# A change to a kernel

A Trainium2 kernel in raw Bass. Each change is traced through the code before it is run; then its result is given, and at the end why.

## The inputs

From the reference program:

~~~python
D_MODEL = 1024
BATCH = 1
SEQ = 256
DEPTH = 2
N_MIXERS = 4
PLE_DIM = 256
ALPHA = (2 * DEPTH) ** 0.25
BETA_INIT = (8 * DEPTH) ** -0.25
LN_EPS = 1e-5
GM_CHUNK = 128
GM_WIDTH = 2 * D_MODEL
GM_GROUPS = 8
FOX_HEADS = 16
FOX_HEAD_DIM = D_MODEL // FOX_HEADS
FOX_BLOCK = 128
GDN_HEADS = 8
GDN_DK = 128
GDN_DV = 128
GDN_CONV = 4
GDN_CHUNK = 64
SSD_INNER = 2 * D_MODEL
SSD_HEAD_DIM = 64
SSD_HEADS = SSD_INNER // SSD_HEAD_DIM
SSD_GROUPS = 4
SSD_STATE = 128
SSD_CONV = 4
SSD_CHUNK = 64
D_FF = 3584
N_EXPERTS = 8
TOP_K = 2
N_LAYERS_PER_MIXER = tuple((DEPTH - m + N_MIXERS - 1) // N_MIXERS for m in range(N_MIXERS))
N_DENSE = (DEPTH + 1) // 2
N_MOE = DEPTH // 2
kernel_name = "hybrid_interleaved_gmlp_fox_gdn_ssd_moe"
~~~

The reference program's inputs, by name, type and shape:

~~~text
x: float32 [1, 256, 1024]
p: float32 [2, 1, 256, 256]
ln_g: float32 [2, 2, 1024]
ln_b: float32 [2, 2, 1024]
gm_w_in: float32 [1, 1024, 4096]
gm_b_in: float32 [1, 4096]
gm_ln_g: float32 [1, 2048]
gm_ln_b: float32 [1, 2048]
gm_w_s: float32 [1, 8, 128, 128]
gm_b_s: float32 [1, 8, 128]
gm_w_out: float32 [1, 2048, 1024]
fox_w_in: float32 [1, 1024, 3088]
fox_b_f: float32 [1, 16]
fox_w_out: float32 [1, 1024, 1024]
gdn_w_in: float32 [0, 1024, 4112]
gdn_conv_w: float32 [0, 4, 3072]
gdn_a_log: float32 [0, 8]
gdn_dt_bias: float32 [0, 8]
gdn_norm_g: float32 [0, 128]
gdn_w_out: float32 [0, 1024, 1024]
ssd_w_in: float32 [0, 1024, 5152]
ssd_conv_w: float32 [0, 4, 3072]
ssd_conv_b: float32 [0, 3072]
ssd_dt_bias: float32 [0, 32]
ssd_a_log: float32 [0, 32]
ssd_d: float32 [0, 32]
ssd_norm_g: float32 [0, 2048]
ssd_w_out: float32 [0, 2048, 1024]
ffn_w_gate: float32 [1, 1024, 3584]
ffn_w_up: float32 [1, 1024, 3584]
ffn_w_down: float32 [1, 3584, 1024]
moe_w_router: float32 [1, 1024, 8]
moe_w_gate: float32 [1, 8, 1024, 3584]
moe_w_up: float32 [1, 8, 1024, 3584]
moe_w_down: float32 [1, 8, 3584, 1024]
ple_w_gate: float32 [2, 1024, 1024]
ple_b_gate: float32 [2, 1024]
ple_w_proj: float32 [2, 256, 1024]
~~~

## The kernel

This version passes the check below. Parts that the changes do not touch are left out, as marked.

~~~python
from contextlib import ExitStack
import concourse.bass as bass
from concourse import mybir
F32 = mybir.dt.float32
F32R = mybir.dt.float32r
BF16 = mybir.dt.bfloat16
I32 = mybir.dt.int32
ALU = mybir.AluOpType
ACT = mybir.ActivationFunctionType
AX = mybir.AxisListType.X
P = 128
W = 512
RAW = 6
SPL = 3
RING = 16
PANEL = 1792
CAP = 96
# ... lines 18 to 21 left out
def build_trunk(nc, x, p, ln_g, ln_b, gm_w_in, gm_b_in, gm_ln_g, gm_ln_b, gm_w_s, gm_b_s, gm_w_out,
                fox_w_in, fox_b_f, fox_w_out, ffn_w_gate, ffn_w_up, ffn_w_down,
                moe_w_router, moe_w_gate, moe_w_up, moe_w_down, ple_w_gate, ple_b_gate, ple_w_proj, out):
    _, S, D = x.shape
# ... lines 26 to 28 left out
    KD = D // P
# ... lines 30 to 36 left out
    NE = moe_w_router.shape[2]
    NJ = F // W
    ALPHA = float((2 * DEPTH) ** 0.25)
    assert T == 2 and D == 2 * W and F % W == 0 and GW == 4 * W and GC * 2 == W and PD == 2 * P
    assert gm_w_s.shape[2] == P and S == 2 * P
# ... lines 42 to 51 left out
    G_PROJ = G_FOUT + D // (2 * P)
    G_MOE = G_PROJ + 1
    NPAN = F // PANEL
    QTR = PANEL // 4
    CH = PANEL // P
    SLOT = PANEL
    X_BLK = 24
    N_RING = NE * NPAN * X_BLK
    CYC = N_RING // RING
    ROUNDS = -(-S // CAP)
    NQ = CAP * 4
    assert N_RING % RING == 0 and F % PANEL == 0 and QTR == CH * G3 and RING * SLOT == (RAW + 2 * SPL + 2) * 4 * W
    assert ROUNDS * CAP >= S and CAP == 3 * G3
    BIG = NE - FEW
    assert CUT == 2 * G3
# ... lines 67 to 83 left out
    assert len(ORDER) == NE * NPAN and FINISHED[-1] == NE - 1
# ... lines 85 to 91 left out
    NGX = 2 + 2 * KD
# ... lines 93 to 110 left out
    def at(name, shape, dt, offset=None):
# ... lines 112 to 114 left out
        if offset is None:
# ... lines 116 to 122 left out
    ring, _ = at("ring", [P, RING, SLOT], F32, ring_at)
    raw_at = cursor[0]
    raw = keep("raw", [P, RAW, 4, W])
    split = keep("split", [P, SPL, 2, 4, W], F32R)
    split1, _ = at("split1", [P, SPL + 1, 2, 4, W], F32R, raw_at + (RAW - 2) * 4 * 4 * W)
# ... lines 128 to 140 left out
    assert nxt <= end_a
# ... lines 142 to 148 left out
    assert nxt <= end_a
    y_out, _ = at("y_out", [P, 2, 3 * 2 * P], F32, par_b_at)
    table = nc.dram_tensor("expert_rows", (TABLE + 1, D), F32)
# ... lines 152 to 195 left out
    assert iota_nxt[0] <= iota_at + 4 * P
# ... lines 197 to 212 left out
    assert w_nxt <= wf_at + 3 * 4 * KD * H
# ... lines 214 to 224 left out
    row_i = keep("row_i", [P, 2, T], I32)
    ph = (cursor[0] + LINE - 1) // LINE * LINE
    u, nxt = at("u", [P, T, GW], F32, ph)
    v, nxt = at("v", [P, T, GW], F32, nxt)
    ws_raw, _ = at("ws_raw", [P, GG, P], F32, ph)
    ws_t, end = at("ws_t", [P, GG, P], F32, nxt)
    acc, nxt = at("acc", [P, T, D], F32, ph)
    xh, _ = at("xh", [P, T, D], F32R, ph)
    bth, nxt = at("bth", [P, 4, S], F32R, nxt)
    btl, nxt = at("btl", [P, 4, S], F32R, nxt)
    ptl1, _ = at("ptl1", [P, PD // P, S], F32R, nxt + 4 * W)
    sg, nxt = at("sg", [P, T, W], F32, nxt)
    hb, nxt = at("hb", [P, T, W], F32, nxt)
    per_layer = nxt
    spare, _ = at("spare", [P, 2, 4, W], F32R, ph + 4 * T * D)
    assert ph + 4 * T * D + 4 * 8 * W == per_layer
    end = max(end, nxt)
    xt, nxt = at("xt", [P, 2, KD, NQ], F32, ph + 4 * T * D)
    rows_in, _ = at("rows_in", [P, 3, D], F32, ph + 4 * T * D)
    m_bt_last, y_nxt = at("m_bt_last", [P, 3, CH, G3], F32, ph + 4 * T * D + 4 * KD * NQ)
    y_last, y_nxt = at("y_last", [P, D], F32, y_nxt)
    assert y_nxt <= nxt
    m_sg, m_nxt = at("m_sg", [P, 3, QTR], F32, nxt)
    end = max(end, m_nxt)
    pn0, nxt = at("pn0", [P, T, PD], F32, per_layer)
    pth, nxt = at("pth", [P, PD // P, S], F32R, nxt)
    ptl, nxt = at("ptl", [P, PD // P, S], F32R, nxt)
    turned_hb, _ = at("turned_hb", [P, 4, S], F32, nxt)
    bth2, half_pp = at("bth2", [P, 4, S], F32R, nxt)
    btl2, _ = at("btl2", [P, 4, S], F32R, half_pp)
    pp0, nxt = at("pp0", [P, T, D], F32, nxt)
    end = max(end, nxt)
    sig = acc
    q_nat, nxt = at("q_nat", [P, T, H, FA], F32, ph)
    k_nat, nxt = at("k_nat", [P, T, H, FA], F32, nxt)
    v_nat, nxt = at("v_nat", [P, T, D], F32, nxt)
    qk_t, nxt = at("qk_t", [P, 2, 2 * S], F32, nxt)
    prob, nxt = at("prob", [P, 3, 3 * P], F32, nxt)
    prob_t, nxt = at("prob_t", [P, 2, 3 * P], F32, nxt)
    nmax = at("nmax", [P, 2, T], F32, nxt)[0]
    rsum = at("rsum", [P, 3, T], F32, nxt + 32)[0]
    rinv = at("rinv", [P, 3, T], F32, nxt + 64)[0]
    end = max(end, nxt + 96)
    assert end <= nc.sbuf_usable_end, (end, nc.sbuf_usable_end)
    ps = [nc.alloc_psum_tensor(f"ps{i}", [P, W], F32) for i in range(8)]
# ... lines 270 to 276 stand in the diff
                    gb=sem(f"gate_biased{i}"), gs=sem(f"gate_sigmoid{i}"))
               for i in range(2)]
    x_landed = [sem(f"x_landed{i}") for i in range(2 * T)]
    chunk_landed = [sem(f"chunk_landed{i}") for i in range(6)]
    chunk_hi = sem("chunk_hi")
    chunk_lo = sem("chunk_lo")
    ws_landed = sem("ws_landed")
    b_in_landed = [sem(f"b_in_landed{i}") for i in range(3)]
    bank_full = sem("bank_full")
    sum_read = sem("sum_read")
    gln_landed = sem("gln_landed")
    bs_landed = sem("bs_landed")
    ln0_landed = sem("ln0_landed")
    ln1_landed = sem("ln1_landed")
    pleb_landed = sem("pleb_landed")
    pn_landed = [sem("pn0_landed"), sem("pn1_landed")]
    wf_landed = sem("wf_landed")
    bf_landed = sem("bf_landed")
    wr_landed = sem("wr_landed")
    out_landed = sem("out_landed")
    const_step = sem("const_step")
    const_ready = sem("const_ready")
    ws_tp = sem("ws_tp")
    ws_copied = sem("ws_copied")
    ws_masked = sem("ws_masked")
    gm_biased = sem("gm_biased")
    gm_gelu = sem("gm_gelu")
    v_normed = sem("v_normed")
    sv_full = sem("sv_full")
    mixed = sem("mixed")
    acc_init = sem("acc_init")
    silu_done = sem("silu_done")
    hid_ready = sem("hid_ready")
    hb_turned = sem("hb_turned")
    hb_hi = sem("hb_hi")
    hb_lo = sem("hb_lo")
    down_hi = sem("down_hi")
    down_lo = sem("down_lo")
    spare_hi = sem("spare_hi")
    part_full = sem("part_full")
    part_added = sem("part_added")
    small_split = sem("small_split")
    small_full = sem("small_full")
    small_copied = sem("small_copied")
    f_full = sem("f_full")
    f_exp = sem("f_exp")
    f_abs = sem("f_abs")
    f_log = sem("f_log")
    f_logf = sem("f_logf")
    c_full = sem("c_full")
    qk_ready = sem("qk_ready")
    fin_copied = sem("fin_copied")
    at_qk = sem("at_qk")
    at_qkc = sem("at_qkc")
    at_log = sem("at_log")
    at_max = sem("at_max")
    at_exp = sem("at_exp")
    at_pt = sem("at_pt")
    at_ptc = sem("at_ptc")
    at_o = sem("at_o")
    at_norm = sem("at_norm")
    at_ohi = sem("at_ohi")
    at_olo = sem("at_olo")
    lg_full = sem("lg_full")
    gap_ready = sem("gap_ready")
    gap_exp = sem("gap_exp")
    mem_ready = sem("mem_ready")
    rank_full = sem("rank_full")
    placed = sem("placed")
    route_ready = sem("route_ready")
    xh_ready = sem("xh_ready")
    xl_ready = sem("xl_ready")
    sel_ready = sem("sel_ready")
    st_full = sem("st_full")
    st_copied = sem("st_copied")
    every_ready = sem("every_ready")
    gx_full = sem("gx_full")
# ... lines 354 to 359 stand in the diff
    zero_made = sem("zero_made")
    zero_stored = sem("zero_stored")
    rows_ready = sem("rows_ready")
    rows_landed = [sem(f"rows_landed{i}") for i in range(3)]
    rows_added = sem("rows_added")
    last_low = sem("last_low")
    last_high = sem("last_high")
    e_silu = sem("e_silu")
    e_hid = sem("e_hid")
    last_full = sem("last_full")
    last_gate = sem("last_gate")
    proj_copied = sem("proj_copied")
    dve_step = sem("dve_step")
    dve_step2 = sem("dve_step2")
    def cols(w, n0, half):
        return w[half * 4 * P:(half + 1) * 4 * P, bass.ds(n0, W)].rearrange("(c p) n -> p c n", p=P)
    def rows(w, k0):
        return w[bass.ds(k0, 2 * P), :].rearrange("(c p) n -> p c n", p=P)
    def flat(t):
        return t.rearrange("p (c t) n -> p c (t n)", c=2)
    def o_chunk(p, which):
        if p < KD // 2:
            return (oth, otl)[which][:, p, :]
        return (hth, htl)[which][:, p, :]
    H_NORM3 = 6 * T
    NB = NE * NPAN
    def gu_at(b):
        return X_BLK * b - 8 if b else 0
    def down_at(b):
        return X_BLK * b + 32 if b < NB - 1 else N_RING - 8
    def rows_used(c):
        return ((c + 1) * D - 1) // SLOT + 1
    def rows_freed(c):
        return (c + 1) * D // SLOT if c < CH - 1 else 8
    def last_slot(end):
        return (end - ring_at - 1) // (4 * SLOT)
    def used_last(end):
        return G_MOE + N_RING - RING + last_slot(end) + 1
    USED_MOE = G_MOE + N_RING
    USED_ALL = G_MOE + ROUNDS * N_RING
    RAW_END = [ring_at + (i + 1) * 4 * 4 * W for i in range(RAW)]
    SPLIT_END = [RAW_END[-1] + (i + 1) * 2 * 4 * 4 * W for i in range(SPL)]
    SPLIT1_END = [RAW_END[-1]] + SPLIT_END
    whole = ExitStack()
    block = whole.enter_context(nc.Block())
    @block.sync
    def _(sp):
        g = [0]
        def load(src, by_rows=False):
            n = g[0]
            g[0] += 1
            slot = n % RAW
            if n >= RAW:
                sp.wait_ge(streams[0]["lo"], n - RAW + 1)
            dst = flat(raw[:, slot]) if by_rows else raw[:, slot]
            sp.dma_start(dst, src).then_inc(raw_landed[slot], 16)
        for i, nb in enumerate(GIN_ORDER):
            for half in range(2):
                if i == 0:
                    for m in range(T):
                        part = slice(half * W, (half + 1) * W)
                        sp.dma_start(h[:, m, part], x[0, m * P:(m + 1) * P, part])\
                            .then_inc(x_landed[half * T + m], 16)
                if i == 0:
                    g[0] += 1
                    for c in range(4):
                        k = 4 * half + c
                        sp.dma_start(raw[:, half, c, :], gm_w_in[0, k * P:(k + 1) * P, nb * W:(nb + 1) * W])\
                            .then_inc(raw_landed[half] if c == 3 else chunk_landed[3 * half + c], 16)
                else:
                    load(cols(gm_w_in[0], nb * W, half))
        for k in range(GW // (2 * P)):
            load(rows(gm_w_out[0], k * 2 * P), True)
        def block_loads(first, g0, gate, up, j, skip=0):
            for n in range(skip, 4):
                wait_load(g0 + n, first + n, cols((gate, up)[n // 2], j * W, n % 2))
        def wait_load(gv, gs, src, by_rows=False):
            slot = gs % RAW
            sp.wait_ge(streams[0]["lo"], gv - RAW + 1)
            dst = flat(raw[:, slot]) if by_rows else raw[:, slot]
            sp.dma_start(dst, src).then_inc(raw_landed[slot], 16)
        def swiglu_loads(first, g0, gate, up, down, headed=False):
            block_loads(first, g0, gate, up, 0, 2 if headed else 0)
            with sp.Fori(1, NJ) as j:
                gj = sp.snap(g0 + 4 + (j - 1) * G_BLK)
                block_loads(first + 4, gj, gate, up, j)
                for k in range(2):
                    wait_load(gj + 4 + k, first + 8 + k, rows(down, (j - 1) * W + k * 2 * P), True)
            for k in range(2):
                n = G_BLK * NJ - 2 + k
                wait_load(g0 + n, first + n, rows(down, (NJ - 1) * W + k * 2 * P), True)
        swiglu_loads(G_FFN, G_FFN, ffn_w_gate[0], ffn_w_up[0], ffn_w_down[0])
        g[0] = G_PLE
        load(rows(ple_w_proj[0], 0), True)
        for nb in range(2):
            for half in range(2):
                load(cols(ple_w_gate[0], nb * W, half))
        for nb in range(N_FIN):
            for half in range(2):
                load(cols(fox_w_in[0], FIN_COLS[nb] * W, half))
        for k in range(D // (2 * P)):
            load(rows(fox_w_out[0], k * 2 * P), True)
        load(rows(ple_w_proj[1], 0), True)
        expert_of = {}
        def find_experts():
            for e in range(1, NE):
                expert_of[e] = sp.value_load(expert_i[0:1, e:e + 1], min_val=0, max_val=NE - 1)
        def expert_cols(w, e, j, k):
            part = w[0, 0:1] if e == 0 else w[0, bass.ds(expert_of[e], 1)]
            return part[:, k * P:(k + 1) * P, j * PANEL:(j + 1) * PANEL].rearrange("e p n -> p e n")
# ... lines 470 to 476 stand in the diff
                e, j = ORDER[b]
                for k in range(2 * KD):
# ... lines 479 to 487 stand in the diff
                    if start < RAW_END[g % RAW] and end > RAW_END[g % RAW] - 4 * 4 * W]
            if held:
                sp.wait_ge(streams[0]["lo"], max(held) + 1)
            held = [g for g in range(G_MOE - SPL, G_MOE)
                    if start < SPLIT_END[g % SPL] and end > SPLIT_END[g % SPL] - 2 * 4 * 4 * W]
            if held:
                sp.wait_ge(streams[0]["used"], max(held) + 1)
            if end > SPLIT_END[-1]:
                sp.wait_ge(lg_full, T)
# ... lines 497 to 504 stand in the diff
                find_experts()
        sp.wait_ge(route_ready, 1)
        with sp.If(sp.value_load(cnt_i[0:1, 0:1], min_val=0, max_val=S + CAP - CUT) > CAP):
# ... lines 508 to 520 stand in the diff
                for i in range(pieces):
                    sp.wait_ge(streams[1]["h"], 2 * T + 1 + 2 * m + nb + i)
                    part = slice(nb * W + i * (W // pieces), nb * W + (i + 1) * (W // pieces))
                    sp.dma_start(out[0, m * P:(m + 1) * P, part], h[:, m, part]).then_inc(out_landed, 16)
        sp.wait_ge(out_landed, 16 * (2 * T + 1))
    @block.gpsimd
    def _(pool):
        step = [0]
        def seq(ins):
            step[0] += 1
            ins.then_inc(const_step, 1)
            pool.wait_ge(const_step, step[0])
        def bcast(dst, src, s):
            pool.dma_start(dst, src.partition_broadcast(P)).then_inc(s, 16)
        seq(pool.memset(ident[:, :], 0.0))
        seq(pool.affine_select(out=ident[:, :], in_=ident[:, :], compare_op=ALU.not_equal, fill=1.0, base=0,
                               pattern=[[-1, P]], channel_multiplier=1))
        seq(pool.memset(ones[:, :], 1.0))
        seq(pool.affine_select(out=upper[:, :], in_=ones[:, :], compare_op=ALU.is_ge, fill=0.0, base=0,
                               pattern=[[1, P]], channel_multiplier=-1))
        seq(pool.memset(mask_f[:, :], 0.0))
        seq(pool.affine_select(out=mask_f[:, :], in_=mask_f[:, :], compare_op=ALU.is_ge, fill=-1e30, base=0,
                               pattern=[[-1, P]], channel_multiplier=1))
        seq(pool.tensor_copy(mask[:, :], mask_f[:, :]))
        seq(pool.tensor_copy(upper_b[:, :], upper[:, :]))
        seq(pool.tensor_copy(ones_b[:, :], ones[:, :]))
        seq(pool.tensor_copy(ident_b[:, :], ident[:, :]))
        seq(pool.iota(iota_i[:, :], pattern=[[1, P]], base=1, channel_multiplier=0))
        seq(pool.tensor_copy(iota[:, :], iota_i[:, :]))
        seq(pool.iota(prio_i[:, :], pattern=[[-1, NE]], base=NE, channel_multiplier=0))
        seq(pool.tensor_copy(prio[:, :], prio_i[:, :]))
        seq(pool.tensor_copy(tie[:, :], prio_i[:, :]))
        seq(pool.tensor_scalar(number[:, :], prio[:, :], -1.0, float(NE), ALU.mult, ALU.add))
        seq(pool.memset(tie[:, 0:1], float(16 * S)))
        seq(pool.memset(short_by[:, 0:BIG], 0.0))
        pool.memset(short_by[:, BIG:NE], float(CAP - CUT)).then_inc(const_ready, 1)
        pool.wait_ge(streams[0]["hi"], 1)
        bcast(b_in[:, GW:GW + W], gm_b_in[0, GW:GW + W], b_in_landed[0])
        pool.wait_ge(streams[0]["hi"], 2)
        pool.dma_start(ws_raw[:, :, :], gm_w_s[0].rearrange("g t s -> t g s")).then_inc(ws_landed, 16)
        pool.wait_ge(streams[0]["hi"], 3)
        bcast(b_in[:, GW + W:2 * GW], gm_b_in[0, GW + W:2 * GW], b_in_landed[1])
        pool.wait_ge(streams[0]["hi"], 5)
        bcast(b_in[:, 0:GW], gm_b_in[0, 0:GW], b_in_landed[2])
        for i, src in enumerate((gm_ln_g, gm_ln_b)):
            bcast(par_b[:, 2 * i:2 * i + 2, :].rearrange("p a d -> p (a d)"), src[0], gln_landed)
# ... lines 567 to 578 left out
                bcast(dst[:, 2 * n, :], ln_g[layer, n], s)
                bcast(dst[:, 2 * n + 1, :], ln_b[layer, n], s)
        pool.wait_ge(gm_biased, 2 * N_GIN)
        norms(ln0, 0, ln0_landed)
        pool.wait_ge(mixed, 2 * T * 2)
        norms(par_b, 1, ln1_landed)
        def gate_rest(n):
            pool.wait_ge(streams[1]["hi"], n + 1)
            pool.tensor_tensor(split1[:, n, 1], raw[:, n], split1[:, n, 0].bitcast(F32), ALU.subtract)\
                .then_inc(streams[1]["lo"], 1)
        pool.wait_ge(streams[0]["used"], G_FFN)
        pool.dma_start(pn0[:, :, :], p[0, 0].rearrange("(m p) n -> p m n", p=P)).then_inc(pn_landed[0], 16)
        pool.wait_ge(streams[0]["h"], 4 * T)
        pool.dma_start(pn1[:, :, :], p[1, 0].rearrange("(m p) n -> p m n", p=P)).then_inc(pn_landed[1], 16)
        pool.wait_ge(rows_ready, 1)
        pool.memset(zeros[0:4, :], 0.0).then_inc(zero_made, 1)
        pool.wait_ge(zero_made, 1)
        pool.dma_start(table[0:1, :].rearrange("o (a n) -> (o a) n", a=4), zeros[0:4, :])\
            .then_inc(zero_stored, 16)
        def gather_rows(first, rows):
            for i in range(2 * T):
                if i == 3:
                    pool.wait_ge(rows_added, first + 1)
                pool.indirect_dma_start(rows_in[:, i % 3, :], None, table[0:rows, :],
                                        bass.IndirectOffsetOnAxis(ap=row_i[:, i // T, i % T:i % T + 1], axis=0))\
                    .then_inc(rows_landed[i % 3], 16)
        pool.wait_ge(zero_stored, 16)
        for b in range(2):
            pool.wait_ge(y_stored[b], 32 * (4 - b))
        gather_rows(0, 1 + ROWS - CUT)
        pool.wait_ge(route_ready, 1)
        with pool.If(pool.value_load(cnt_i[0:1, 0:1], min_val=0, max_val=S + CAP - CUT) > CAP):
            pool.wait_ge(rows_ready, 2)
            for b in range(2):
                pool.wait_ge(y_stored[b], 32 * (4 * ROUNDS - b))
            gather_rows(2 * T, 1 + TABLE - CUT)
        for n in range(4):
            gate_rest(n)
    @block.scalar
    def _(act):
        s0 = streams[0]
        def round_hi(g, times=1):
            slot, ss = g % RAW, g % SPL
            act.wait_ge(raw_landed[slot], 16 * (g // RAW + 1))
            if g >= SPL:
# ... lines 624 to 630 stand in the diff
            act.wait_ge(raw_landed[gs % RAW], rv * 16)
            act.wait_ge(s0["used"], gv - SPL + 1)
            nc.scalar.copy(split[:, gs % SPL, 0], raw[:, gs % RAW]).then_inc(s0["hi"], 1)
        nt = [0, 0]
        def tp_hi(dst, n=W, which=0):
            st = streams[which]
            act.wait_ge(st["tp"], nt[which] + 1)
            bank = ps[6 + nt[which] % 2]
            nc.scalar.copy(dst, bank[:, 0:n].rearrange("p (c t) -> p c t", t=P)).then_inc(st["tp_hi"], 1)
            nt[which] += 1
        def stream_t(dst, q, m):
            return dst[:, 4 * q:4 * q + 4, m * P:(m + 1) * P]
        def ln_sqrt(k, which=0, m=slice(None)):
            act.wait_ge(streams[which]["var"], k)
            nc.scalar.activation(std[:, m], var[:, m], ACT.Sqrt).then_inc(streams[which]["std"], 1)
        def stream_hi(which=0):
            for q in range(2):
                for m in range(T):
                    tp_hi(stream_t(hth, q, m), W, which)
        def norm_sqrt(k, m, which=0):
            ln_sqrt((0 if which else 1 + (k - 1) * T) + m + 1, which, slice(m, m + 1))
        def tile_hi(m, which=0):
            for q in range(2):
                tp_hi(stream_t(hth, q, m), W, which)
        def chunk_hi_of(half, c):
            act.wait_ge(raw_landed[half] if c == 3 else chunk_landed[3 * half + c], 16)
            nc.scalar.copy(split[:, half, 0, c, :], raw[:, half, c, :]).then_inc(s0["hi"] if c == 3 else chunk_hi, 1)
        for m in range(T):
            tp_hi(stream_t(hth, 0, m))
        for c in range(2):
            chunk_hi_of(0, c)
        for m in range(T):
            tp_hi(stream_t(hth, 1, m))
        for c in range(2, 4):
            chunk_hi_of(0, c)
        for c in range(4):
            chunk_hi_of(1, c)
        for i in range(N_GIN):
            round_hi(2 * i + 2)
            round_hi(2 * i + 3)
            act.wait_ge(gm_biased, T * (i + 1))
            nb = GIN_ORDER[i] * W
            dst = u[:, :, nb:nb + W] if nb < GW else v[:, :, nb - GW:nb - GW + W]
            nc.scalar.activation(dst, dst, ACT.Gelu_apprx_tanh).then_inc(gm_gelu, 1)
            if i == 4:
                ln_sqrt(1)
        for q in range(5):
# ... lines 678 to 680 left out
            if q >= 1:
                round_hi(G_GOUT + 2 * q, times=2 if q == 4 else 1)
                if q == 3:
                    act.wait_ge(raw_landed[(G_FFN + 1) % RAW], 16 * ((G_FFN + 1) // RAW + 1))
                    act.wait_ge(s0["tp_lo"], 3 * 2 * T)
                    nc.scalar.copy(spare[:, 0], raw[:, (G_FFN + 1) % RAW]).then_inc(spare_hi, 1)
# ... lines 687 to 706 left out
        def dense_block(j, gj, rj):
            def rnd(k):
                round_at(gj + k, g + 4 + k, rj + ((g + 4 + k) // RAW - (g + 4) // RAW))
# ... lines 710 to 720 left out
        with act.Fori(1, NJ - 1) as j:
            gj = act.snap(g + 4 + (j - 1) * G_BLK)
            rj = act.snap((g + 4) // RAW + j)
            dense_block(j, gj, rj)
            round_at(gj + 6, g + 10, rj + ((g + 10) // RAW - (g + 4) // RAW))
        g_last = g + 4 + (NJ - 2) * G_BLK
        assert g_last % SPL == (g + 4) % SPL and g_last % RAW == (g + 4) % RAW
        dense_block(NJ - 1, g_last, (g + 4) // RAW + NJ - 1)
# ... lines 729 to 732 left out
        act.wait_ge(raw_landed[(g + G_DENSE - 1) % RAW], 16 * ((g + G_DENSE - 1) // RAW + 1))
        act.wait_ge(s0["used"], g + G_DENSE - SPL)
        for i in range(2):
            nc.scalar.copy(split[:, (g + G_DENSE - 1) % SPL, 0, 2 * i:2 * i + 2, :],
                           raw[:, (g + G_DENSE - 1) % RAW, 2 * i:2 * i + 2, :]).then_inc(s0["hi"] if i else down_hi, 1)
# ... lines 738 to 742 left out
        def ple(g0, ready, last):
            st = streams[0]
# ... lines 745 to 755 left out
        def last_ple():
            st = streams[1]
# ... lines 758 to 868 left out
        def store(e, ready, reuse, copied, row):
            b = FINISHED.index(e) % 2
            act.wait_ge(s0["used"], ready)
            if reuse is not None:
# ... lines 873 to 886 left out
        def experts(r, blocks=range(NB)):
            used0, full0, store0, copy0, row0, hid0, gx0 = [0 if r is None else act.snap(r * n)
                                                            for n in (N_RING, 1, 32 * NE // 2, 2 * NE, ROWS, NB, NGX)]
            for b in blocks:
                e, j = ORDER[b]
                act.wait_ge(s0["used"], used0 + (G_MOE + gu_at(b) + KD))
                if b or r is not None:
                    act.wait_ge(bt_ready, hid0 + b)
# ... lines 895 to 898 left out
                if b == 0:
                    rest_gathered(gx0)
                if b == 0 and r is None:
# ... lines 902 to 904 left out
                if b and ORDER[b - 1][1] == NPAN - 1:
                    done = ORDER[b - 1][0]
                    n = FINISHED.index(done)
                    store(done, used0 + (G_MOE + down_at(b - 1) + 8),
                          None if r is None and n < 2 else store0 + 32 * (n // 2),
                          copy0 + 2 * (n + 1), row0 + (1 + first_row(done)))
# ... lines 911 to 918 left out
        experts(None, range(NB - 1))
        with act.If(most > CAP):
            experts(None, [NB - 1])
            act.wait_ge(rows_added, 2 * T)
            with act.Fori(1, ROUNDS) as r:
                store(NE - 1, act.snap(G_MOE + r * N_RING), act.snap(r * (32 * NE // 2) - 32), act.snap(r * (2 * NE)),
                      act.snap(r * ROWS - (CUT - 1)))
                for b in range(2):
                    act.wait_ge(y_stored[b], act.snap(r * (32 * NE // 2)))
# ... lines 928 to 935 left out
        with act.If(most <= CAP):
            experts(None, [NB - 1])
# ... lines 938 to 949 left out
    def _(dve):
        s0 = streams[0]
        step = [0, 0]
        def seq(ins, which=0):
# ... lines 954 to 957 left out
        def rest_lo(g, times=1):
            slot, ss = g % RAW, g % SPL
            dve.wait_ge(s0["hi"], g + 1)
            nc.vector.tensor_tensor(split[:, ss, 1], raw[:, slot], split[:, ss, 0].bitcast(F32), ALU.subtract)\
                .then_inc(s0["lo"], times)
        def rest_at(gv, gs):
            dve.wait_ge(s0["hi"], gv + 1)
            nc.vector.tensor_tensor(split[:, gs % SPL, 1], raw[:, gs % RAW], split[:, gs % SPL, 0].bitcast(F32),
                                    ALU.subtract).then_inc(s0["lo"], 1)
        nt = [0, 0]
        def tp_lo(dst, hi, n=W, which=0):
            st = streams[which]
# ... lines 970 to 976 left out
        def stream_lo(q, m, which=0):
            tp_lo(stream_t(htl, q, m), stream_t(hth, q, m), W, which)
        def ln_var(n_stats, which=0):
            for m in range(T):
                seq(nc.vector.bn_aggr(mv[:, m, :], stats[:, m, 0:n_stats, :].rearrange("p a b -> p (a b)")), which)
            nc.vector.tensor_scalar(var[:, :], mv[:, :, 1], LN_EPS, None, ALU.add)\
                .then_inc(streams[which]["var"], 1)
        def ln_rstd(k, which=0, m=slice(None)):
            dve.wait_ge(streams[which]["std"], k)
# ... lines 986 to 990 left out
        def centre(t, m, part, gain, which=0):
# ... lines 992 to 996 left out
        def acc_stats(m, half, which=0):
            seq(nc.vector.bn_stats(stats[:, m, half, :], acc[:, m, half * W:(half + 1) * W]), which)
        def norm(k, total, par, n, which=0, meanwhile=None):
            for m in range(T):
# ... lines 1001 to 1011 left out
                if m == T - 1 and meanwhile is not None:
                    meanwhile(0)
                seq(nc.vector.bn_aggr(mv[:, m, :], stats[:, m, 0:2, :].rearrange("p a b -> p (a b)")), which)
                nc.vector.tensor_scalar(var[:, m:m + 1], mv[:, m, 1:2], LN_EPS, None, ALU.add)\
                    .then_inc(streams[which]["var"], 1)
                if m == T - 1 and meanwhile is not None:
                    meanwhile(1)
                for half in range(2):
# ... lines 1020 to 1023 left out
                    scale_bias(h, acc, m, part, par[:, 2 * n + 1, part]).then_inc(streams[which]["h"], 1)
# ... lines 1025 to 1117 left out
        nc.vector.tensor_tensor(spare[:, 1], raw[:, (G_FFN + 1) % RAW], spare[:, 0].bitcast(F32), ALU.subtract)
# ... lines 1119 to 1178 left out
        with dve.Fori(1, NJ - 1) as j:
            gj = dve.snap(g + 4 + (j - 1) * G_BLK)
# ... lines 1181 to 1183 left out
        assert g_last % SPL == (g + 4) % SPL and g_last % RAW == (g + 4) % RAW
# ... lines 1185 to 1191 left out
        for i in range(2):
            dve.wait_ge(s0["hi"] if i else down_hi, g + G_DENSE if i else 1)
            nc.vector.tensor_tensor(split[:, ss, 1, 2 * i:2 * i + 2, :],
                                    raw[:, (g + G_DENSE - 1) % RAW, 2 * i:2 * i + 2, :],
# ... lines 1196 to 1198 left out
        def ple(g0, pp, last):
            st = streams[0]
# ... lines 1201 to 1217 left out
        def last_ple():
            st = streams[1]
# ... lines 1220 to 1322 left out
        def select_first(slot):
            for m in range(T):
                ins = nc.vector.tensor_scalar(every[:, m, 0, :], iota[:, 0:CAP], slot(m), None, ALU.is_equal)
            ins.then_inc(every_ready, 1)
        def select_rest(at_e):
            for half, first in ((0, 1), (1, 4)):
                n = 4 * half + 4 - first
                for m in range(T):
                    ramp = iota[:, 0:CAP].rearrange("p (a s) -> p a s", a=1).broadcast_to([P, n, CAP])
                    slot = slots[:, m, at_e(first, n)].rearrange("p (e a) -> p e a", a=1).broadcast_to([P, n, CAP])
                    ins = nc.vector.tensor_tensor(every[:, m, first:first + n, :], ramp, slot, ALU.is_equal)
                ins.then_inc(every_ready, 1)
        def rest_x(first, m):
            dve.wait_ge(xh_ready, first + (m + 1))
# ... lines 1337 to 1436 left out
        def experts(r, blocks=range(NB)):
            used0, silu0, hid0, full0, gx0 = [0 if r is None else dve.snap(r * n) for n in (N_RING, 3 * NB, NB, 1, NGX)]
            def hidden(b):
                dve.wait_ge(s0["used"], used0 + (G_MOE + gu_at(b) + 2 * KD))
# ... lines 1441 to 1447 left out
            def turn(b, s, groups, t, q):
                tokens, feats = slice(t * G3, (t + 1) * G3), slice(s * G3, (s + 1) * G3)
                part = m_sg[tokens, q:q + 1, :].rearrange("p q (n c) -> p (q c) n", c=CH)
                return nc.vector.transpose((m_bt_last if b == NB - 1 else m_bt)[feats, groups, :, :], part)
            def turn_hidden(b):
                dve.wait_ge(e_hid, hid0 + (b + 1))
                if 0 < b < NB - 1:
                    dve.wait_ge(s0["used"], used0 + (G_MOE + down_at(b - 1) + 8))
# ... lines 1456 to 1462 left out
            for b in blocks:
                e, j = ORDER[b]
                hidden(b)
                if b == 0:
                    rest_gathered(gx0)
                    dve.wait_ge(gx_full, gx0 + NGX)
                turn_hidden(b)
                if (e, j) == (NE - 1, SEL_J):
                    if r is not None:
                        dve.wait_ge(st_full, full0)
                    select(slice(e, e + 1) if r is None else bass.ds(dve.snap(r * NE + e), 1))
                if r is None:
# ... lines 1475 to 1483 left out
        experts(None, range(NB - 1))
        with dve.If(most > CAP):
            experts(None, [NB - 1])
            with dve.Fori(1, ROUNDS) as r:
                for m in range(T):
                    rest_x(dve.snap(r * T), m)
                select_first(lambda m: slots[:, m, bass.ds(dve.snap(r * NE), 1)])
                select_rest(lambda e, n: bass.ds(dve.snap(r * NE + e), n))
# ... lines 1492 to 1508 left out
        with dve.If(most <= CAP):
            experts(None, [NB - 1])
# ... lines 1511 to 1519 left out
    def _(pe):
        s0 = streams[0]
        def mm(o, a, b, start, stop):
            return nc.tensor.matmul(o, a, b, start=start, stop=stop)
        def mm3(o, ah, al, slot, c, start, stop):
            w = spare if slot is None else split[:, slot]
# ... lines 1526 to 1529 left out
        def turn(srcs, which=0):
            st = streams[which]
# ... lines 1532 to 1538 left out
        def turned(which=0):
            pe.wait_ge(streams[which]["tp_lo"], nt[which])
        def quarter(t, m, q):
            return [t[:, m, (4 * q + c) * P:(4 * q + c + 1) * P] for c in range(4)]
        def cols_granules(g, banks, st=s0, g_of=None, fresh=None, between=None):
            for half in range(2):
                if fresh is not None:
                    pe.wait_ge(st["tp_lo"], fresh + T * (half + 1))
                pe.wait_ge(st["lo"], g + half + 1)
                for c in range(4):
                    k = 4 * half + c
                    for m in range(T):
                        tok = slice(m * P, (m + 1) * P)
                        last = mm3(ps[banks[m]][:, :], hth[:, k, tok], htl[:, k, tok],
                                   ((g if g_of is None else g_of) + half) % SPL, c, k == 0, k == KD - 1)
                last.then_inc(st["used"], 1)
                if half == 0 and between is not None:
                    between()
        def cols_by_tile(g, banks, fresh, between=None):
            for m in range(T):
                tok = slice(m * P, (m + 1) * P)
                for half in range(2):
# ... lines 1561 to 1570 left out
                    if m == 0 and half == 1 and between is not None:
                        between()
        def rows_granule(g, ah, al, k0, first, final, banks=(0, 1, 2, 3)):
            pe.wait_ge(s0["lo"], g + 1)
            for kk in range(2):
                for m in range(T):
                    tok = slice(m * P, (m + 1) * P)
                    for half in range(2):
                        last = mm3(ps[banks[2 * m + half]][:, :], ah[:, k0 + kk, tok], al[:, k0 + kk, tok], g % SPL,
                                   2 * kk + half, first and kk == 0, final and kk == 1)
# ... lines 1581 to 1672 left out
        def turn_half(q, which=0):
            for m in range(T):
                n_h[0] += 1
                pe.wait_ge(streams[which]["h"], n_h[0])
                turn(quarter(h, m, q), which)
        def turn_tile(m, which=0, between=None):
            for q in range(2):
                n_h[0] += 1
                if q and between is not None:
                    between()
                pe.wait_ge(streams[which]["h"], n_h[0])
# ... lines 1684 to 1687 left out
        def down(gv, gs, n0, between=None):
            pe.wait_ge(s0["lo"], gv + 2)
            for i in range(2 * T):
                m, half = i // 2, i % 2
                if i == 2 and between is not None:
# ... lines 1693 to 1720 left out
        with pe.Fori(1, NJ - 1) as j:
            dense_block(j, pe.snap(g + 4 + (j - 1) * G_BLK))
# ... lines 1723 to 1743 left out
        def last_ple(between):
            st = streams[1]
# ... lines 1746 to 1768 left out
        def small(bank, n, wsh, wsl, fresh, tiles=range(T)):
            for m in tiles:
                tok = slice(m * P, (m + 1) * P)
                o = ps[bank][0:n, tok]
                for k in range(KD):
                    if fresh is not None and k % 4 == 0:
# ... lines 1775 to 1886 left out
        for i in range(N_FIN):
            if i == 2 or i == 3:
                pe.wait_ge(fin_copied, T * (i - 1))
            elif i > 3:
# ... lines 1891 to 1893 left out
            elif i < 3:
# ... lines 1895 to 1920 left out
        pe.wait_ge(at_olo, KD)
        rows_last(G_FOUT + 2, hth, htl, 4)
        fresh = nt[0]
        turn_tile(0)
        pe.wait_ge(sum_read, 2 * T + 2)
        rows_granule(G_PROJ, pth1, ptl1, 0, True, True, banks=(4, 5, 0, 1))
        pe.wait_ge(sum_read, 4 * T)
        small(2, NE, wrh, wrl, fresh, (0,))
        turn_tile(1)
        small_turn(3, NE, 2, (0,)).then_inc(lg_full, 1)
        pe.wait_ge(proj_copied, 3 * T)
        small(4, NE, wrh, wrl, fresh, (1,))
        small_turn(5, NE, 3, (1,)).then_inc(lg_full, 1)
        keep_busy(7, 26)
        pe.wait_ge(mem_ready, T)
        prefix(2, NE, member_b, upper_b, ones_b)
        mm(ps[2][:, T * NE:(T + 1) * NE], ones_b[:, :], member_b[:, 0, :], True, False)
        mm(ps[2][:, T * NE:(T + 1) * NE], ones_b[:, :], member_b[:, 1, :], False, True).then_inc(rank_full, 1)
        def gather_expert_0(x_at, at_e):
            pe.wait_ge(xh_ready, x_at)
            pe.wait_ge(xl_ready, x_at)
            pe.wait_ge(every_ready, at_e)
            for k in range(KD):
                o = ps[FIRST_BANKS[k // 4]][:, k % 4 * CAP:(k % 4 + 1) * CAP]
                for x in (xh, xl):
                    for m in range(T):
                        last = mm(o, x[:, m, k * P:(k + 1) * P], every[:, m, 0, :], x is xh and m == 0,
                                  x is xl and m == T - 1)
                if k % 4 == 3:
                    last.then_inc(gx_full, 1)
        def gather_rest(at_e, gx0):
            for n in range(2 * KD):
                half, k = n // KD, n % KD
                if k == 0:
                    pe.wait_ge(every_ready, at_e + (half + 1))
                if n >= 3:
                    pe.wait_ge((gx_act, gx_dve)[(n - 3) % 2], gx0 + (2 + (n - 3) // 2))
                e0 = 4 * half if half else 1
                o = ps[REST_BANKS[n % 3]][:, 0:(4 * half + 4 - e0) * CAP]
                for x in (xh, xl):
                    for m in range(T):
                        one = every[:, m, e0:4 * half + 4, :].rearrange("p e s -> p (e s)")
                        last = mm(o, x[:, m, k * P:(k + 1) * P], one, x is xh and m == 0, x is xl and m == T - 1)
                last.then_inc(gx_full, 1)
        def scatter_last(bank, m, half):
# ... lines 1966 to 1982 stand in the diff
                            for t in range(4):
                                if narrow(b):
                                    grp, quarter = t % 2, t // 2 * 2 + q
                                else:
                                    grp, quarter = (t, q) if t < 3 else (q, 3)
                                tok = e % 4 * CAP + grp * G3
                                last = mm(ps[bank][t * G3:(t + 1) * G3, 0:QTR], xt[:, e // 4, k, tok:tok + G3],
                                          ring[:, slot, quarter * QTR:(quarter + 1) * QTR], k == 0, k == KD - 1)
                        last.then_inc(s0["used"], 1)
            def down(b):
                pe.wait_ge(bt_ready, hid0 + (b + 1))
                j = ORDER[b][1]
                bt = m_bt_last if b == NB - 1 else m_bt
# ... lines 1996 to 2003 stand in the diff
                        for t in range(4):
                            last = mm(ps[5][t * G3:(t + 1) * G3, :], bt[:, t % 2, c, :],
                                      row[:, t // 2 * W:(t // 2 + 1) * W], j == 0 and c == 0,
                                      j == NPAN - 1 and c == CH - 1)
                    else:
                        for t, q, n in PIECES:
                            grp, n0 = (t, q) if t < 3 else (q, 3)
                            last = mm(ps[2 + q // 2][t * G3:(t + 1) * G3, q % 2 * 2 * P:(q % 2 + n) * 2 * P],
                                      bt[:, grp, c, :], row[:, n0 * 2 * P:(n0 + n) * 2 * P],
                                      j == 0 and c == 0 and q != 1, j == NPAN - 1 and c == CH - 1 and (n == 2 or q != 0))
                    freed = rows_freed(c) - (rows_freed(c - 1) if c else 0)
                    if freed:
                        last.then_inc(s0["used"], freed)
            def select_turn():
                pe.wait_ge(sel_ready, sel0 + 1)
                for m in range(T):
                    last = nc.tensor.transpose(ps[4][0:CAP, m * P:(m + 1) * P], sel[:, m, :], ident[:, :])
                last.then_inc(st_full, 1)
            for b in range(NB + 1):
                if b < NB:
                    if b == 0:
                        pe.wait_ge(gx_act, gx0 + 1)
                        pe.wait_ge(gx_dve, gx0 + 1)
                    else:
                        pe.wait_ge(e_hid, hid0 + b)
                    if b == 1:
                        pe.wait_ge(gx_act, gx0 + (1 + KD))
                        pe.wait_ge(gx_dve, gx0 + (1 + KD))
                    gate_up(b)
                    if b == 0:
                        pe.wait_ge(route_ready, 1)
                        gather_rest(at_e, gx0)
                    if ORDER[b] == (NE - 1, SEL_J + 1):
                        select_turn()
                if b:
                    e, j = ORDER[b - 1]
                    if j == 0 and e not in (0, BIG):
                        pe.wait_ge(y_copied, copy0 + 2 * (FINISHED.index(e - 1) + 1))
                    elif j == 0 and r is not None:
                        pe.wait_ge(y_copied, copy0)
                    down(b - 1)
        def last_stage(sel_done):
            for m in range(T):
                for half in range(2):
                    if m == 0:
# ... lines 2049 to 2063 left out
        with pe.If(most > CAP):
            with pe.Fori(1, ROUNDS) as r:
                pe.wait_ge(y_copied, pe.snap(r * (2 * NE)))
                gather_expert_0(pe.snap((r + 1) * T), pe.snap(r * 3 + 1))
# ... lines 2068 to 2070 left out
_INS = ["x", "p", "ln_g", "ln_b", "gm_w_in", "gm_b_in", "gm_ln_g", "gm_ln_b", "gm_w_s", "gm_b_s", "gm_w_out",
        "fox_w_in", "fox_b_f", "fox_w_out", "ffn_w_gate", "ffn_w_up", "ffn_w_down",
        "moe_w_router", "moe_w_gate", "moe_w_up", "moe_w_down", "ple_w_gate", "ple_b_gate", "ple_w_proj"]
# ... lines 2074 to 2089 left out
~~~

## The check

Each version is built for the chip and then run in the instruction-level simulator with its race detector on. The run must end, and the outputs must be finite and agree with the reference within bounds. A version can fail by a data race, a semaphore race, a deadlock, NaN or inf, wrong values, a read of memory that it has not written, or a refusal by the build. The simulator fills memory that was never written with NaN and refuses most reads of bytes that still belong to an earlier tile. The race detector takes semaphore waits and drains, with what follows from them, as order. Queue order serves between TensorE's matmuls and transposes, except in the row-tile case below; on another engine it does not order a compute instruction's write after an earlier compute instruction's read, whatever the distance. It also counts as data races, when nothing orders them, two engines on one PSUM bank and 32-partition quadrant, reads included; two matmuls from different row tiles of one tiling mode into one bank and quadrant; and two Pool instructions in which different Q7 cores both read or both write the same 16 partitions, the cores being counted from each operand's start partition. A wait on an engine's compute instruction covers its earlier compute instructions. Most reads of SBUF or PSUM bytes last written under another tensor's name are refused, padding included.

## Change 1, to the kernel above

~~~diff
--- before.py
+++ after.py
@@ -270,7 +270,6 @@
     def sem(name):
         return nc.alloc_semaphore(name)
     raw_landed = [sem(f"raw_landed{i}") for i in range(RAW)]
-    raw_landed2 = [sem(f"raw_landed2_{i}") for i in range(4)]
     streams = [dict(hi=sem(f"hi_split{i}"), lo=sem(f"lo_split{i}"), used=sem(f"used{i}"),
                     tp=sem(f"tp_filled{i}"), tp_hi=sem(f"tp_hi{i}"), tp_lo=sem(f"tp_lo{i}"),
                     var=sem(f"ln_var{i}"), std=sem(f"ln_std{i}"), h=sem(f"h_ready{i}"),
@@ -354,6 +353,7 @@
     gx_act = sem("gx_act")
     gx_dve = sem("gx_dve")
     ring_landed = [sem(f"ring_landed{i}") for i in range(RING)]
+    down_landed = [sem(f"down_landed{i}") for i in range(4)]
     bt_ready = sem("bt_ready")
     y_copied = sem("y_copied")
     y_stored = [sem(f"y_stored{i}") for i in range(2)]
@@ -470,7 +470,7 @@
         def expert_rows(w, e, j, i):
             part = w[0, 0:1] if e == 0 else w[0, bass.ds(expert_of[e], 1)]
             part = part[:, j * PANEL:(j + 1) * PANEL, :].rearrange("e (p c) n -> p e (c n)", p=P)
-            return part[:, :, i * SLOT:(i + 1) * SLOT]
+            return part[:, :, i * 2 * SLOT:(i + 1) * 2 * SLOT]
         def ring_load(n):
             slot, landed = n % RING, ring_landed[n % RING]
             for b in range(max(0, n // X_BLK - 2), min(NB, n // X_BLK + 2)):
@@ -479,9 +479,12 @@
                     if n == gu_at(b) + k:
                         w = (moe_w_gate, moe_w_up)[k // KD]
                         sp.dma_start(ring[:, slot:slot + 1], expert_cols(w, e, j, k % KD)).then_inc(landed, 16)
-                for i in range(8):
-                    if n == down_at(b) + i:
-                        sp.dma_start(ring[:, slot:slot + 1], expert_rows(moe_w_down, e, j, i)).then_inc(landed, 16)
+                for i in range(4):
+                    if n == down_at(b) + 2 * i:
+                        sp.dma_start(ring[:, slot:slot + 2].rearrange("p (a s) n -> p a (s n)", a=1),
+                                     expert_rows(moe_w_down, e, j, i)).then_inc(down_landed[i], 16)
+        def second_half(n):
+            return any(n in range(down_at(b) + 1, down_at(b) + 8, 2) for b in range(NB))
         def ring_space(n):
             start, end = ring_at + n * 4 * SLOT, ring_at + (n + 1) * 4 * SLOT
             held = [g for g in range(G_MOE - RAW, G_MOE)
@@ -497,8 +500,8 @@
         for n in range(N_RING):
             if n < RING:
                 ring_space(n)
-            else:
-                sp.wait_ge(streams[0]["used"], G_MOE + n - RING + 1)
+            elif not second_half(n):
+                sp.wait_ge(streams[0]["used"], G_MOE + n - RING + (2 if second_half(n + 1) else 1))
             ring_load(n)
             if n == RING - 1:
                 sp.wait_ge(placed, 1)
@@ -508,13 +511,15 @@
             for r in range(1, ROUNDS):
                 find_experts()
                 for n in range(N_RING):
-                    sp.wait_ge(streams[0]["used"], G_MOE + r * N_RING + n - RING + 1)
+                    if not second_half(n):
+                        sp.wait_ge(streams[0]["used"],
+                                   G_MOE + r * N_RING + n - RING + (2 if second_half(n + 1) else 1))
                     ring_load(n)
             sp.wait_ge(streams[0]["used"], USED_ALL)
         for n in range(4):
             sp.wait_ge(streams[0]["used"], used_last(RAW_END[n]))
             sp.dma_start(raw[:, n], cols(ple_w_gate[1], n // 2 * W, n % 2))\
-                .then_inc(raw_landed2[n], 16)
+                .then_inc(raw_landed[n], 16)
         for m in range(T):
             for nb in range(2):
                 pieces = 2 if nb == 1 and m == T - 1 else 1
@@ -624,7 +629,7 @@
                 act.wait_ge(s0["used"], g - SPL + 1)
             nc.scalar.copy(split[:, ss, 0], raw[:, slot]).then_inc(s0["hi"], times)
         def gate_hi(n):
-            act.wait_ge(raw_landed2[n], 16)
+            act.wait_ge(raw_landed[n], 16 * (-(-(G_MOE - n) // RAW) + 1))
             act.wait_ge(s0["used"], used_last(SPLIT1_END[n]))
             nc.scalar.copy(split1[:, n, 0], raw[:, n]).then_inc(streams[1]["hi"], 1)
         def round_at(gv, gs, rv):
@@ -1966,17 +1971,19 @@
             return mm(ps[bank][:, :], sel_t[0:CUT, m * P:(m + 1) * P], y_last[0:CUT, half * W:(half + 1) * W],
                       True, True)
         def experts(r):
-            land0, hid0, copy0, sel0, gx0 = [0 if r is None else pe.snap(r * n)
-                                             for n in (16 * CYC, NB, 2 * NE, 1, 1 + KD)]
+            land0, down0, hid0, copy0, sel0, gx0 = [0 if r is None else pe.snap(r * n)
+                                             for n in (16 * NB, 16 * NB, NB, 2 * NE, 1, 1 + KD)]
             silu0, at_e = [n if r is None else pe.snap(r * step + n) for step, n in ((3 * NB, 0), (3, 1))]
-            def landed(n):
-                pe.wait_ge(ring_landed[n % RING], land0 + 16 * (n // RING + 1))
+            def landed(b, n):
+                pe.wait_ge(ring_landed[n % RING], land0 + 16 * (b + 1))
                 return n % RING
+            def down_has(b, i):
+                pe.wait_ge(down_landed[i], down0 + 16 * (b + 1))
             def gate_up(b):
                 e = ORDER[b][0]
                 for which, banks in enumerate((gate_banks(b), up_banks(b))):
                     for k in range(KD):
-                        slot = landed(gu_at(b) + which * KD + k)
+                        slot = landed(b, gu_at(b) + which * KD + k)
                         for q, bank in enumerate(banks):
                             if which == 1 and k == 0 and bank in gate_banks(b):
                                 pe.wait_ge(e_silu, silu0 + (3 * b + gate_banks(b).index(bank) + 1))
@@ -1996,8 +2003,8 @@
                 got = 0
                 first = down_at(b) % RING
                 for c in range(CH):
-                    while got < rows_used(c):
-                        assert landed(down_at(b) + got) == first + got
+                    while 2 * got < rows_used(c):
+                        down_has(b, got)
                         got += 1
                     row = ring[:, first:first + 8].rearrange("p s n -> p (s n)")[:, c * D:(c + 1) * D]
                     if narrow(b):
~~~

### Trace

**Step 1. Hunks in order.**
- `raw_landed2` (4 semaphores) is removed.
- `down_landed` (4 semaphores) is added.
- `expert_rows` slices 2 × SLOT columns instead of SLOT.
- `ring_load` issues 4 down loads per block into slot pairs, each raising `down_landed[i]` by 16. `second_half(n)` marks the odd positions of those pairs.
- The round 0 space wait is skipped for second halves and raised by one for first halves.
- The later-round space wait changes the same way, and the final PLE gate loads raise `raw_landed[n]`.
- `gate_hi` waits on `raw_landed[n]` with a computed count.
- PE `experts`: `land0` becomes 16·NB per round, `down0` is added, `landed(b, n)` waits 16·(b+1), and `down_has(b, i)` is added.
- PE `down` waits once per pair of slots.

**Step 2. Numbers.** F = 3584 and PANEL = 1792 give NPAN = 2, NB = 16, N_RING = 384. `gu_at`: 0, 16, 40, 64, …, 352 for b = 0, 1, 2, 3, …, 15. `down_at`: 32, 56, 80, …, 368 for b = 0, 1, 2, …, 14, and `N_RING - 8` = 376 for b = 15. Blocks of down loads are 24 positions apart, except that the last two are 8 apart. `down_at % 16` is 0 or 8, so a pair starts on an even slot no higher than 14 and never wraps.

**Step 3. Is the wide transfer well shaped?** The source "e (p c) n -> p e (c n)" has 14·1024 = 14336 columns per partition, and four slices of 3584 cover it exactly. The destination `ring[:, slot:slot + 2]` rearranged with a=1 is [P, 1, 3584], contiguous within a partition. Positions 2i and 2i+1 hold what two single loads held. In `down`, `rows_used` for c = 0 is 1, so got goes to 1; for c = 13 it is 8, so got stops at 4. Every byte of row c lies inside the pairs waited for. Shapes and coverage agree.

**Step 4. Is the ring slot free when the pair is written?** For n = 32, the wait is used ≥ G_MOE + 32 − 16 + 2 = G_MOE + 18, so positions 16 and 17 are consumed; the pair overwrites slots 0 and 1, which those positions held. Middle, n = 56: used ≥ G_MOE + 42, positions 40 and 41 consumed. Last, n = 382: used ≥ G_MOE + 368, positions 366 and 367 consumed. The skipped second half was covered by the first. No overwrite race here.

**Step 5. Can the extra +1 deadlock?** A first half always waits on two gate/up positions (16, 17; 40, 41; 360, 361). These were loaded earlier and are consumed without needing position n. PE consumes in ring order, gate_up(b) then down(b−1). It closes, and position 0 of later rounds keeps the old formula because `second_half` is false there.

**Step 6. Ring counts for gate/up.** `ring_landed[s]` is now raised only by gate/up loads. Each block's 16 positions touch all 16 slots once, so block b is the (b+1)-th increment and a round adds 16·16 = `16 * NB`. Could two increments of one slot be in flight together? Gate/up loads on one slot are 16 or 32 positions apart, and the later one waits until position n−16 was consumed, which follows PE's wait on the earlier load. This semaphore is sound.

**Step 7. `raw_landed[n]` for the final gate loads.** Slot n was loaded by each g < G_MOE with g % RAW = n, in number ceil((G_MOE − n)/RAW), which `-(-(G_MOE - n) // RAW)` gives; +1 is the new load. `round_hi` uses `16 * (g // RAW + 1)` on the same slots, so that counting matches. The earlier loads were all consumed before SP issues this one behind `used_last`. No rival increment exists.

**Step 8. `down_landed[i]`, ordinary blocks.** Block b raises it from 16b to 16(b+1), and `down_has` waits for 16·(b+1). Can the load of block b+1 be issued before PE has met block b's wait? For b = 0, i = 0: the next is n = 56, which waits for used ≥ G_MOE + 42. Positions 32–39 (down 0) were consumed by then, after PE's wait. For b = 13 (n = 344 + 2i) against b = 14 (368 + 2i): used ≥ G_MOE + 354 + 2i lies past 351. Ordered.

**Step 9. `down_landed[i]`, the last two blocks.** Block 14 is issued at 368 + 2i after used ≥ G_MOE + 354 + 2i. Block 15 is issued at 376 + 2i after used ≥ G_MOE + 362 + 2i. That threshold says only that gate_up(15), positions 352–367, has gone as far as 361 + 2i. Even i = 3 needs only 368, the end of gate_up(15). PE runs `gate_up(15)` and only then `down(14)`, whose `down_has(14, i)` waits for 16·15 = 240. So SP may issue block 15's load i while block 14's load i is still in flight, both adding 16 to one semaphore that stands at 224.

Does queue order save it? Both loads come from SP. The Trainium skill's DMA page states that completion is not FIFO per issuing engine, and that two DMAs in flight sharing a semaphore let a later one's early engine completions fill the count. The wait for 240 can therefore be met by block 15's increments instead of block 14's. No other wait of SP between 368 and 376 covers the landing of block 14: its intervening waits name only `used` values up to gate_up(15). Before the change these loads used `ring_landed` of slots 0–7 and 8–15, all distinct, so no such sharing existed.

**Step 10. Consequence for memory.** If block 15 meets the wait, PE reads slots 0–7 while block 14's bytes are not ordered before the read. That is the secondary data hazard, caused by the same ambiguous wait. With in-order timing the values would still come out right.

**Step 11. Later rounds.** Round 1's down(0), n = 32, waits past round 0's end, so it is ordered after down(15); `down0` = 256r matches. The same 14/15 overlap repeats each round.

**Step 12. Weighing.** Shapes, slot reuse, `ring_landed` and `raw_landed` hold. The one fault is that blocks 14 and 15, 8 positions apart, share `down_landed[i]` with nothing separating their increments. It exists in the order relation on every run, whatever the timing. The forecast is a semaphore race at PE's wait for 240, with the unordered ring read as its follower.

Verdict before the run: it fails with a semaphore race (chance of passing: 7 in 100).

### Result

The version failed with a semaphore race.

~~~text
SemaphoreRace: PE (I-15050) waits for semaphore $232 down_landed0 >= 240, which can be met by SP (I-1618) (incremented it to 240) and also by SP (I-1638) (incremented it to 256): on hardware the wait may pass after either.
~~~

## Trying a fix

Step 9 found this: PE's wait on $232 `down_landed0` >= 240 is `down_has(14, 0)`; I-1618 is likely block 14's load at n = 368, reaching 240, and I-1638 block 15's at n = 376, reaching 256, with nothing ordering the second behind the first.

~~~diff
--- before.py
+++ after.py
@@ -472,5 +472,5 @@
             part = part[:, j * PANEL:(j + 1) * PANEL, :].rearrange("e (p c) n -> p e (c n)", p=P)
             return part[:, :, i * 2 * SLOT:(i + 1) * 2 * SLOT]
-        def ring_load(n):
+        def ring_load(n, r=0):
             slot, landed = n % RING, ring_landed[n % RING]
             for b in range(max(0, n // X_BLK - 2), min(NB, n // X_BLK + 2)):
@@ -482,4 +482,6 @@
                 for i in range(4):
                     if n == down_at(b) + 2 * i:
+                        if b == NB - 1:
+                            sp.wait_ge(down_landed[i], 16 * (r * NB + NB - 1))
                         sp.dma_start(ring[:, slot:slot + 2].rearrange("p (a s) n -> p a (s n)", a=1),
                                      expert_rows(moe_w_down, e, j, i)).then_inc(down_landed[i], 16)
@@ -515,5 +517,5 @@
                         sp.wait_ge(streams[0]["used"],
                                    G_MOE + r * N_RING + n - RING + (2 if second_half(n + 1) else 1))
-                    ring_load(n)
+                    ring_load(n, r)
             sp.wait_ge(streams[0]["used"], USED_ALL)
         for n in range(4):
~~~

SP now issues block 15's load i only after block 14's has landed, at 240, 496 or 752 by round. The increment to 256 thus follows those that PE's wait counted, for all four semaphores. The new wait needs only a transfer already issued, so no cycle arises, and no semaphore is added. Other pairs are already ordered through `used`. A hidden fault in left-out lines remains the main risk. Chance of passing: 91 in 100.

The patched version passed the check.

The pass confirms that ordering the two loads of each `down_landed[i]` removes the reported race; the patched version was not run on a chip. The patch cures the fault and keeps the wide transfers. It gives up the overlap of block 14's load i with block 15's, and SP's later loads queue behind that wait. A second set of four semaphores, chosen by block parity with halved counts, is another place to mend if that many semaphores can be freed first, untested. The run took the three edits together.

## Why change 1 failed

The Trainium skill's DMA page decides it: only the full increment says that a DMA has landed, and two DMAs in flight on one semaphore can fill each other's counts. An increment that a wait does not count is safe once it is ordered after the wait or after the increments counted. Before the change, blocks 14 and 15 raised `ring_landed` of different slots, 0 to 7 and 8 to 15.

A chip would be harmed too: the wait may pass before all of block 14's down weights have landed, and PE could then read stale ring bytes (not run).

The trace in hindsight. The forecast of a semaphore race was right, and step 9 decided it. The data race that step 10 names as a follower was not reported apart from it, and the patched version, which only makes block 15's load i wait until block 14's has landed, passes without it.

Step 7 rested partly on left-out lines of the earlier `raw` consumers; the patched version keeps that reuse of `raw_landed`, and the check accepts it. It also keeps the wide transfers and the +2 space waits, so the pass supports steps 3 to 5.

To carry over. When loads move from per-slot semaphores to one semaphore per piece index, take each pair of successive loads that share it, the closest first (here the last two blocks, at 368 and 376), and check that the second is issued only after the consumer's wait on the first, or after the first has landed.
